# A change to a kernel

A Trainium2 kernel in Tile. Each change is traced through the code before it is run; then its result is given, and at the end why.

## The inputs

From the reference program:

~~~python
D_MODEL = 1024
BATCH = 1
SEQ = 2048
DEPTH = 1
CHUNK = 64
RWKV_HEADS = 16
RWKV_HEAD_DIM = 64
RWKV_WIDTH = RWKV_HEADS * RWKV_HEAD_DIM
DECAY_LORA = 64
ICLR_LORA = 64
S5_GROUPS = 32
S5_GROUP_DIM = 16
S5_WIDTH = S5_GROUPS * S5_GROUP_DIM
S5_STATE = 64
SHIFT_WIDTH = 3 * RWKV_WIDTH + DECAY_LORA + ICLR_LORA
IN_WIDTH = SHIFT_WIDTH + RWKV_WIDTH + 2 * S5_WIDTH + 2 * D_MODEL
SPLIT_POINTS = (SHIFT_WIDTH,
                SHIFT_WIDTH + RWKV_WIDTH,
                SHIFT_WIDTH + RWKV_WIDTH + S5_WIDTH,
                SHIFT_WIDTH + RWKV_WIDTH + 2 * S5_WIDTH,
                SHIFT_WIDTH + RWKV_WIDTH + 2 * S5_WIDTH + D_MODEL)
RWKV_SPLITS = (RWKV_WIDTH, 2 * RWKV_WIDTH, 3 * RWKV_WIDTH, 3 * RWKV_WIDTH + DECAY_LORA)
RMS_EPS = 1e-6
LNX_EPS = 64e-5
DT_MIN = 1e-3
DT_MAX = 1e-1
kernel_name = 'rwkv7_s5_gated_hybrid_block'
_first_inputs = setup_inputs
_narrow_inputs = setup_inputs
~~~

The reference program's inputs, by name, type and shape:

~~~text
x: float32 [1, 2048, 1024]
norm_g: float32 [1, 1024]
w_in: float32 [1, 1024, 7296]
mu_shift: float32 [1, 3200]
w0: float32 [1, 1024]
w_up: float32 [1, 64, 1024]
a0: float32 [1, 1024]
a_up: float32 [1, 64, 1024]
k_k: float32 [1, 1024]
k_a: float32 [1, 1024]
r_k: float32 [1, 16, 64]
lnx_g: float32 [1, 1024]
lnx_b: float32 [1, 1024]
lam_re: float32 [1, 32, 64]
lam_im: float32 [1, 32, 64]
log_dt: float32 [1, 32]
b_re: float32 [1, 32, 64, 16]
b_im: float32 [1, 32, 64, 16]
c_re: float32 [1, 32, 16, 64]
c_im: float32 [1, 32, 16, 64]
d_skip: float32 [1, 32, 16]
w_glu: float32 [1, 512, 1024]
b_glu: float32 [1, 1024]
p_a: float32 [1, 1024, 1024]
p_b: float32 [1, 512, 1024]
w_out: float32 [1, 1024, 1024]
final_g: float32 [1024]
~~~

## The kernel

This version passes the check below. Parts that the changes do not touch are left out, as marked.

~~~python
import math
from contextlib import ExitStack
import concourse.bass as bass
import concourse.tile as tile
from concourse import mybir
from concourse._compat import with_exitstack
from concourse.masks import make_identity
F32 = mybir.dt.float32
F32R = mybir.dt.float32r
AF = mybir.ActivationFunctionType
ALU = mybir.AluOpType
PSUM = bass.MemoryType.PSUM
DRAM = bass.MemoryType.DRAM
P = 128
T = 2048
D = 1024
NP = 8
TB = 512
NTB = T // TB
C = 64
NC = TB // C
G = 32
GB = 8
SC = 8
NCH = T // SC
EH = math.exp(-0.5)
MAGIC = 12582912.0
C1 = 6.28125
# ... lines 29 to 62 left out
):
    nc = tc.nc
    pe, dve, act, pool, sp = nc.tensor, nc.vector, nc.scalar, nc.gpsimd, nc.sync
    x = x[0]
    out = out[0]
    w_in, w_glu, p_a, p_b, w_out = w_in[0], w_glu[0], p_a[0], p_b[0], w_out[0]
    const = ctx.enter_context(tc.tile_pool(name="const", bufs=1))
    wp = ctx.enter_context(tc.tile_pool(name="wp", bufs=2))
    psg = ctx.enter_context(tc.tile_pool(name="psg", bufs=2, space=PSUM))
    psm = ctx.enter_context(tc.tile_pool(name="psm", bufs=3, space=PSUM))
    dram = ctx.enter_context(tc.tile_pool(name="dram", bufs=1, space=DRAM))
    def dtile(name, shape):
        return dram.tile(shape, F32, tag=name, name=name)
# ... lines 76 to 84 left out
    def ctile(name, shape, dt=F32):
        return const.tile(shape, dt, tag=name, name=name)
    ident = ctile("ident", [P, P])
    make_identity(nc, ident)
    cen = ctile("cen", [P, P])
    ones = ctile("ones", [P, P])
    pool.memset(ones, 0.0)
    for i in range(2):
        pool.memset(ones[64 * i:64 * i + 64, 64 * i:64 * i + 64], 1.0)
# ... lines 94 to 106 left out
    mhalf = ctile("mhalf", [P, 1])
# ... lines 108 to 110 left out
    prows = wp.tile([P, 4, P], F32, tag="raw", name="prows")[0:93, 0, :]
    o = 0
    for src, n in ((mu_shift, 25), (w0, 8), (a0, 8), (k_k, 8), (k_a, 8), (r_k, 8), (lnx_g, 8), (lnx_b, 8), (d_skip, 4), (b_glu, 8)):
# ... lines 114 to 116 left out
        sp.dma_start(out=prows[o:o + n, :], in_=s.rearrange("(n p) -> n p", p=P))
        o += n
    pps = psm.tile([P, 512], F32, tag="m", name="pps")
# ... lines 120 to 128 left out
    def mu(i):
        return prm[:, i:i + 1]
    def omm(i):
        return pd[:, i:i + 1]
    def col(base, i, tl=None):
        tl = prm if tl is None else tl
        return tl[:, base + i:base + i + 1]
    def load_w(src, nk, name):
        parts = []
        for a in range(0, nk, 4):
            raw = wp.tile([P, 4, P], F32, tag="raw", name=f"raw_{name}_{a}")
            sp.dma_start(out=raw, in_=src[a * P:(a + 4) * P, :].rearrange("(k p) c -> p k c", p=P))
            hi = wp.tile([P, 4, P], F32R, tag="whi", bufs=3, name=f"whi_{name}_{a}")
            lo = wp.tile([P, 4, P], F32R, tag="wlo", bufs=3, name=f"wlo_{name}_{a}")
            split(hi, lo, raw)
            parts.append((hi, lo))
        return parts
    def gemm_g(ps, w, xs, nk, n=2):
        xhi, xlo = xs
        for k in range(nk):
            hi, lo = w[k // 4]
            pe.matmul(ps, hi[:, k % 4, :], xhi[:, k, :], start=(k == 0), stop=False)
            pe.matmul(ps, hi[:, k % 4, :], xlo[:, k, :], start=False, stop=False)
            pe.matmul(ps, lo[:, k % 4, :], xhi[:, k, :], start=False, stop=(k == nk - 1))
            if k % n == n - 1:
                yield 3 * n
    def gemm(ps, w, xs, nk):
        for _ in gemm_g(ps, w, xs, nk):
            pass
    def split(hi, lo, src, scale=None):
        if scale is None:
            act.copy(hi, src)
            dve.tensor_tensor(out=lo, in0=src, in1=hi.bitcast(F32), op=ALU.subtract)
        else:
            act.activation(out=hi, in_=src, func=AF.Copy, scale=scale)
            dve.scalar_tensor_tensor(out=lo, in0=src, scalar=scale, in1=hi.bitcast(F32), op0=ALU.mult, op1=ALU.subtract)
    with ExitStack() as ph1:
        one = ph1.enter_context(tc.tile_pool(name="one", bufs=1))
        up = ph1.enter_context(tc.tile_pool(name="up", bufs=2))
        u1 = ph1.enter_context(tc.tile_pool(name="u1", bufs=1))
        zp = ph1.enter_context(tc.tile_pool(name="zp", bufs=3))
        sm = ph1.enter_context(tc.tile_pool(name="sm", bufs=3))
        hp = ph1.enter_context(tc.tile_pool(name="hp", bufs=2))
        pst = ph1.enter_context(tc.tile_pool(name="pst", bufs=2, space=PSUM))
        pso = ph1.enter_context(tc.tile_pool(name="pso", bufs=1, space=PSUM))
        drx = ph1.enter_context(tc.tile_pool(name="drx", bufs=2, space=DRAM))
        carry = one.tile([P, 25], F32, tag="carry", name="carry")
        pool.memset(carry, 0.0)
        ust = one.tile([P, NP, C], F32, tag="ust", name="ust")
        pool.memset(ust, 0.0)
        HS = (slice(0, 64), slice(64, 128))
        selr = one.tile([P, 4, 32], F32, tag="selr", name="selr")
# ... lines 181 to 184 left out
        scv = one.tile([P, 2], F32, tag="scv", name="scv")
# ... lines 186 to 189 left out
        def c3(t):
            return t.rearrange("p (c t) -> p c t", t=C)
        H, XW, XA, Z, GT, U = {}, {}, {}, {}, {}, {}
        def phase_a(tb):
            ngb = up.tile([P, D], F32, tag="BT", name=f"ngb{tb}")
            sp.dma_start(out=ngb, in_=norm_g[0].partition_broadcast(P))
            hhi = hp.tile([P, 8, TB], F32R, tag="hhi", name=f"hhi{tb}")
            hlo = hp.tile([P, 8, TB], F32R, tag="hlo", name=f"hlo{tb}")
            H[tb] = (hhi, hlo)
            for j in range(TB // P):
                t0 = tb * TB + j * P
                xf = u1.tile([P, D], F32, tag="IX", name=f"x_{tb}_{j}")
                sp.dma_start(out=xf, in_=x[t0:t0 + P, :])
                ht = up.tile([P, D], F32, tag="SU", name=f"h_{tb}_{j}")
                ss = sm.tile([P, 1], F32, tag="ss", name=f"ss_{tb}_{j}")
                act.activation(out=ht, in_=xf, func=AF.Square, accum_out=ss)
                dve.tensor_scalar(out=ss, in0=ss, scalar1=1.0 / D, scalar2=1e-6, op0=ALU.mult, op1=ALU.add)
                pool.tensor_tensor(out=ss, in0=ss, in1=mhalf, op=ALU.pow)
                dve.scalar_tensor_tensor(out=ht, in0=xf, scalar=ss, in1=ngb, op0=ALU.mult, op1=ALU.mult)
                for q in range(2):
                    ps = psm.tile([P, 4, P], F32, tag="m", name=f"tps_{tb}_{j}_{q}")
                    for i in range(4):
                        k = 4 * q + i
                        pe.transpose(ps[:, i, :], ht[:, k * P:(k + 1) * P], ident)
                    split(hhi[:, 4 * q:4 * q + 4, j * P:(j + 1) * P], hlo[:, 4 * q:4 * q + 4, j * P:(j + 1) * P], ps)
                yield 8
        def shift(ps, dst, ci):
            act.activation(out=dst, in_=ps, func=AF.Copy, scale=omm(ci))
            dve.scalar_tensor_tensor(out=dst[:, 1:TB], in0=ps[:, 0:TB - 1], scalar=mu(ci), in1=dst[:, 1:TB], op0=ALU.mult, op1=ALU.add)
            dve.scalar_tensor_tensor(out=dst[:, 0:1], in0=carry[:, ci:ci + 1], scalar=mu(ci), in1=dst[:, 0:1], op0=ALU.mult, op1=ALU.add)
            act.copy(carry[:, ci:ci + 1], ps[:, TB - 1:TB])
        def tile_gemm(src, tbs, name, fin):
            w = load_w(src, 8, name)
            for tb in tbs:
                ps = psg.tile([P, TB], F32, tag="g", name=f"p{name}_{tb}")
                yield from gemm_g(ps, w, H[tb], 8)
                fin(tb, ps)
        def lora(half):
            def fin(tb, ps):
                zl = u1.tile([P, TB], F32, tag="sq", bufs=2, name=f"zl{tb}")
                shift(ps, zl, 24)
                act.activation(out=zl[0:64], in_=zl[0:64], func=AF.Tanh)
                XW[tb] = hp.tile([P, TB], F32R, tag="xw", name=f"xw{tb}")
                XA[tb] = hp.tile([P, TB], F32R, tag="xa", name=f"xa{tb}")
                act.copy(XW[tb][0:64], zl[0:64])
                act.copy(XA[tb][64:128], zl[64:128])
                dve.tensor_tensor(out=XW[tb][64:128], in0=zl[0:64], in1=XW[tb][0:64].bitcast(F32), op=ALU.subtract)
                dve.tensor_tensor(out=XA[tb][0:64], in0=zl[64:128], in1=XA[tb][64:128].bitcast(F32), op=ALU.subtract)
            yield from tile_gemm(w_in[:, 3072:3200], (2 * half, 2 * half + 1), f"lora{half}", fin)
        def rkv(half, p):
            for i, key in enumerate(("r", "k", "v")):
                def fin(tb, ps):
                    dst = zp.tile([P, TB], F32, tag=key, bufs=4 if key == "v" else 3, name=f"z{key}{tb}_{p}")
                    shift(ps, dst, i * 8 + p)
                    Z[p, tb, key] = dst
                yield from tile_gemm(w_in[:, i * D + p * P:i * D + (p + 1) * P], (2 * half, 2 * half + 1), f"{key}{half}{p}", fin)
        base = {"u": 4224, "ga": 3200, "gb": 4736, "ma": 5248, "mb": 6272}
        def extra(half, kind, i):
            c0 = base[kind] + i * P
            def fin(tb, ps):
                nm = f"{kind}{i}_{tb}"
                t = u1.tile([P, TB], F32, tag="sq", bufs=2, name="ex" + nm)
                if kind == "gb" or kind == "ga":
                    act.activation(out=t, in_=ps, func=AF.Tanh, scale=0.5)
                    dve.scalar_tensor_tensor(out=t, in0=t, scalar=1.0, in1=ps, op0=ALU.add, op1=ALU.mult)
                    sp.dma_start(out=(gb_d if kind == "gb" else ga_d)[tb][i * P:(i + 1) * P, :], in_=t)
                elif kind == "u":
                    act.copy(t.rearrange("p (s c) -> p c s", s=SC), ps.rearrange("p (c s) -> p c s", s=SC))
                    sp.dma_start(out=us_d[i][:, :, tb * 64:(tb + 1) * 64], in_=t.rearrange("p (s c) -> p s c", s=SC))
                else:
                    act.activation(out=t, in_=ps, func=AF.Tanh, scale=0.5)
                    dst = sa_d if kind == "ma" else sb_d
                    sp.dma_start(out=dst[tb][i * P:(i + 1) * P, :], in_=t)
            yield from tile_gemm(w_in[:, c0:c0 + P], (2 * half, 2 * half + 1), f"{kind}{half}{i}", fin)
        def prep1(p, tb):
# ... lines 265 to 268 left out
            lraw = wp.tile([P, 2, P], F32, tag="lraw", bufs=1, name="lraw" + n)
# ... lines 270 to 272 left out
            lhi = wp.tile([P, 2, P], F32R, tag="lhi", bufs=1, name="lhi" + n)
            llo = wp.tile([P, P], F32R, tag="llo", bufs=1, name="llo" + n)
# ... lines 275 to 277 left out
            psi = psm.tile([P, TB], F32, tag="m", name="psi" + n)
            pe.matmul(psi, lhi[:, 1, :], xa, start=True, stop=False)
            pe.matmul(psi, llo[64:128, :], xa[64:128, :], start=False, stop=True)
            th = u1.tile([P, TB], F32, tag="tha", name="tha" + n)
            act.activation(out=th, in_=psi, func=AF.Tanh, bias=col(33, p, pd), scale=0.5)
            sq = u1.tile([P, TB], F32, tag="sq", bufs=2, name="sq" + n)
            act.activation(out=sq, in_=k, func=AF.Square, scale=col(41, p))
            u["sq"] = sq
            psw = psm.tile([P, TB], F32, tag="m", name="psw" + n)
            pe.matmul(psw, lhi[:, 0, :], xw, start=True, stop=False)
            pe.matmul(psw, llo[0:64, :], xw[0:64, :], start=False, stop=True)
            g = u1.tile([P, TB], F32, tag="G", name="G" + n)
# ... lines 290 to 292 left out
            eg = u1.tile([P, TB], F32, tag="eG", name="eG" + n)
            act.activation(out=eg, in_=g, func=AF.Exp)
            dec = sm.tile([P, NC, 1], F32, tag="dec", name="dec" + n)
# ... lines 296 to 298 left out
            kh = u1.tile([P, TB], F32, tag="kh", name="kh" + n)
            dve.tensor_scalar(out=kh, in0=th, scalar1=col(41, p, pd), scalar2=col(49, p, pd), op0=ALU.mult, op1=ALU.add)
            dve.tensor_tensor(out=kh, in0=k, in1=kh, op=ALU.mult)
            bk = u1.tile([P, NC, 3, C], F32, tag="BK", name="BK" + n)
# ... lines 303 to 306 left out
            ar = up.tile([P, NC, 2 * C], F32, tag="AR", bufs=3, name="AR" + n)
# ... lines 308 to 325 left out
        def post1(p, tb):
            n = f"_{p}_{tb}"
            u = U[p, tb]
            po = u["po"]
            y = u1.tile([P, TB], F32, tag="y", name="y" + n)
            act.copy(y, po)
            sq = u1.tile([P, TB], F32, tag="ysq", name="ysq" + n)
            act.activation(out=sq, in_=po, func=AF.Square)
            u["y"], u["ysq"] = y, sq
            gt = GT[p, tb] = u1.tile([P, TB], F32, tag="gt", name="gt" + n)
            sp.dma_start(out=gt, in_=ga_d[tb][p * P:(p + 1) * P, :])
        def sums(a, b, i):
            ps = psm.tile([P, TB], F32, tag="m", name=f"sums{i}")
            srcs = [(0, U[a]["sq"]), (1, U[a]["rk"])] if a else []
            if b:
                srcs.append((2, U[b]["ysq"]))
            lo_, hi_ = 32 * srcs[0][0], 32 * srcs[-1][0] + 32
            for q, t in srcs:
                pe.matmul(ps[32 * q:32 * q + 32, :], selr[:, q, :], t, start=True, stop=True)
            rows = u1.tile([P, TB], F32, tag="ysq", name=f"rows{i}")
            for q, _ in srcs:
                dve.tensor_copy(rows[32 * q:32 * q + 32], ps[32 * q:32 * q + 32]) if q != 1 else act.copy(rows[32:64], ps[32:64])
            sd = drx.tile([6, TB], F32, tag="sd", name=f"sd{i}")
            sd2 = drx.tile([4, TB], F32, tag="sd2", name=f"sd2{i}")
            for q, _ in srcs:
                sp.dma_start(out=sd[2 * q:2 * q + 2, :], in_=rows[34 * q:34 * q + 2, :])
            cmp_ = sm.tile([P, 16], F32, tag="cmp", name=f"cmp{i}")
            if a:
                sp.dma_start(out=cmp_[0:64], in_=sd[0:2].rearrange("r (a b) -> (r a) b", b=16))
            if b:
                sp.dma_start(out=cmp_[64:128], in_=sd[4:6].rearrange("r (a b) -> (r a) b", b=16))
            ps_ = slice(0 if a else 64, 128 if b else 64)
            dve.tensor_scalar(out=cmp_[ps_], in0=cmp_[ps_], scalar1=scv[ps_, 0:1], scalar2=scv[ps_, 1:2], op0=ALU.mult, op1=ALU.add)
            dve.tensor_scalar(out=cmp_[ps_], in0=cmp_[ps_], scalar1=1e-24, scalar2=None, op0=ALU.max)
            pool.tensor_tensor(out=cmp_[ps_], in0=cmp_[ps_], in1=mhalf[ps_].to_broadcast([ps_.stop - ps_.start, 16]), op=ALU.pow)
            if a:
                sp.dma_start(out=sd2[0:2].rearrange("r (a b) -> (r a) b", b=16), in_=cmp_[0:64])
            if b:
                sp.dma_start(out=sd2[2:4].rearrange("r (a b) -> (r a) b", b=16), in_=cmp_[64:128])
            if a:
                rn = u1.tile([P, TB], F32, tag="rn", name=f"rn{i}")
                rkb = up.tile([P, TB], F32, tag="rkv", bufs=3, name=f"rkb{i}")
                for h in range(2):
                    sp.dma_start(out=rkb[HS[h]], in_=sd[2 + h].partition_broadcast(64))
                    sp.dma_start(out=rn[HS[h]], in_=sd2[h].partition_broadcast(64))
                U[a]["rn"], U[a]["rkb"] = rn, rkb
            if b:
                rs = u1.tile([P, TB], F32, tag="ysq", name=f"rs{i}")
                for h in range(2):
                    sp.dma_start(out=rs[HS[h]], in_=sd2[2 + h].partition_broadcast(64))
                U[b]["rs"] = rs
        def post2(p, tb):
            n = f"_{p}_{tb}"
            u = U.pop((p, tb))
            y = u["y"]
            dve.scalar_tensor_tensor(out=y, in0=y, scalar=col(65, p), in1=u["rs"], op0=ALU.mult, op1=ALU.mult)
            dve.scalar_tensor_tensor(out=y, in0=u["rkv"], scalar=col(73, p), in1=y, op0=ALU.add, op1=ALU.add)
            dve.scalar_tensor_tensor(out=y, in0=y, scalar=0.5, in1=GT.pop((p, tb)), op0=ALU.mult, op1=ALU.mult)
            sp.dma_start(out=ya_d[tb][p * P:(p + 1) * P, :], in_=y)
        am = amask.rearrange("p a t -> p (a t)").unsqueeze(1).to_broadcast([P, 4, 2 * C])
        def prep2(p, tb):
# ... lines 387 to 389 left out
            at = up.tile([P, NC, 2, 2 * C], F32, tag="AT", name="AT" + n)
            ld = drx.tile([2, NC, 2, 32, 32], F32, tag="ld", name="ld" + n)
            for c2 in range(NC // 4):
                pas = [psm.tile([P, 4, 2 * C], F32, tag="m", name=f"A{n}_{c2}_{h}") for h in range(2)]
# ... lines 394 to 404 left out
            ix = u1.tile([P, 32, 32], F32, tag="IX", name="IX" + n)
# ... lines 406 to 408 left out
            bt = up.tile([P, NC, 2, C], F32, tag="BT", name="BT" + n)
            for h in range(2):
                pb = psm.tile([P, NC, C], F32, tag="m", name=f"pb{n}_{h}")
# ... lines 412 to 415 left out
            su = up.tile([P, NC, P], F32, tag="SU", name="SU" + n)
            u.update(su=su, at=at, bt=bt)
            pv = psm.tile([P, NC, C], F32, tag="m", name="pv" + n)
# ... lines 419 to 427 left out
            rf = u1.tile([P, 8, 32], F32, tag="RF", name="RF" + n)
            tm = u1.tile([P, 8, 32], F32, tag="TM", name="TM" + n)
# ... lines 430 to 440 left out
            rd = drx.tile([4, 2, NC, 2, 8, 32], F32, tag="rd", name="rd" + n)
            sp.dma_start(out=rd.rearrange("q h c b a t -> (q h c b) a t"), in_=rf)
            r64 = up.tile([P, NC, C], F32, tag="R64", name="R64" + n)
# ... lines 444 to 450 left out
            yield
            yield
            t11 = u1.tile([P, NC, 32], F32, tag="T11", name="T11" + n)
            zt = u1.tile([P, NC, 32], F32, tag="ZT", name="ZT" + n)
            for h in range(2):
                dve.transpose(t11[64 * h:64 * h + 32], r64[64 * h:64 * h + 32, :, 0:32])
            pz = psm.tile([P, TB], F32, tag="m", name="pz" + n)
# ... lines 458 to 466 left out
            pr = psm.tile([P, TB], F32, tag="m", name="pr" + n)
# ... lines 468 to 475 left out
        def scan(p, tb):
            n = f"_{p}_{tb}"
            u = U[p, tb]
            ar, at, r64, bt, decs, su = (u[k] for k in ("ar", "at", "r64", "bt", "dec", "su"))
            po = u["po"] = pso.tile([P, TB], F32, tag="o", name="po" + n)
            for c in range(NC):
                dec = decs[:, c, :]
                cur = su[:, c, :]
                px = pst.tile([P, 512], F32, tag="st", name=f"px{n}_{c}")
                for h in range(2):
                    pe.matmul(px[HS[h], 0:C], at[:, c, h, 0:C], cur[:, HS[h]], start=True, stop=True)
                oc = po[:, c * C:(c + 1) * C]
                for h in range(2):
                    pe.matmul(oc[HS[h]], cur[HS[h], HS[h]], ar[HS[h], c, C:2 * C], start=True, stop=False)
                us = sm.tile([P, C], F32, tag="us", name=f"us{n}_{c}")
                for h in range(2):
                    pool.tensor_scalar(out=us[HS[h]], in0=cur[HS[h], HS[h]], scalar1=dec[HS[h]], scalar2=None, op0=ALU.mult)
                rh = sm.tile([P, C], F32, tag="rh", name=f"rh{n}_{c}")
                dve.tensor_copy(rh, px[:, 0:C])
                yield
                pu = pst.tile([P, 512], F32, tag="st", name=f"pu{n}_{c}")
                for h in range(2):
                    pe.matmul(pu[HS[h], 0:C], r64[HS[h], c, :], rh[HS[h]], start=True, stop=True)
                dve.tensor_copy(cur[0:64, 0:64], pu[0:64, 0:C])
                act.copy(cur[64:128, 64:128], pu[64:128, 0:C])
                yield
                pn = pst.tile([P, 512], F32, tag="st", name=f"pn{n}_{c}")
                for h in range(2):
                    pe.matmul(pn[HS[h], 0:C], bt[:, c, h, :], cur[:, HS[h]], start=True, stop=True)
                for h in range(2):
                    if c + 1 < NC:
                        nxt = su[HS[h], c + 1, HS[h]]
                    elif tb % 2 == 0:
                        nxt = U[p, tb + 1]["su"][HS[h], 0, HS[h]]
                    else:
                        nxt = ust[HS[h], p, :]
                    dve.scalar_tensor_tensor(out=nxt, in0=pn[HS[h], 0:C], scalar=dec[HS[h]], in1=us[HS[h]], op0=ALU.mult, op1=ALU.add)
                for h in range(2):
                    pe.matmul(oc[HS[h]], cur[:, HS[h]], at[:, c, h, C:2 * C], start=False, stop=True)
                yield
        units = [(p, tb) for half in range(2) for p in range(NP) for tb in (2 * half, 2 * half + 1)]
        NU = len(units)
        def drain(g):
            for _ in g:
                pass
        def chain(gs):
            for g in gs:
                yield from g
        for half in range(2):
            exs = [("ga", 0), ("ga", 1)]
            rest = [("gb", i) for i in range(4)] + [("ma", i) for i in range(8)] + [("mb", i) for i in range(8)]
            for q in range(2, 8):
                exs += rest[:3] + [("ga", q)]
                rest = rest[3:]
            exs += rest
            ex = iter([("u", i) for i in range(4)] + exs)
            def extras(n):
                return [extra(half, *e) for e in [next(ex, None) for _ in range(n)] if e]
            L = units[16 * half:16 * half + 16]
            if half == 0:
                for tb in (2 * half, 2 * half + 1):
                    drain(phase_a(tb))
                drain(lora(half))
                drain(rkv(half, 0))
            p1 = prep1(*L[0])
            next(p1)
            sums(L[0], None, f"s0{half}")
            drain(chain(extras(2)))
            drain(p1)
            drain(rkv(half, 1))
            gm = chain(extras(2))
            p2 = prep2(*L[0])
            p1 = prep1(*L[1])
            next(p1)
            sums(L[1], None, f"s1{half}")
            for _ in range(16):
                next(p2, None)
                next(gm, None)
            drain(p2)
            drain(p1)
            drain(gm)
            for n in range(17):
                sc = scan(*L[n]) if n < 16 else iter(())
                p2 = prep2(*L[n + 1]) if n + 1 < 16 else iter(())
                if n < 12:
                    gs = extras(1 if n % 2 else 3)
                    if n % 2:
                        gs = [rkv(half, n // 2 + 2)] + gs
                elif n < 14:
                    gs = extras(2)
                elif half == 0 and n == 14:
                    gs = [phase_a(2), phase_a(3), lora(1)]
                elif half == 0 and n == 15:
                    gs = [rkv(1, 0)]
                else:
                    gs = []
                gm = chain(gs)
                a = L[n + 2] if n + 2 < 16 else None
                b = L[n - 1] if n >= 1 else None
                p1 = prep1(*a) if a else iter(())
                for slot in range(24):
# ... lines 577 to 579 left out
                    if slot < 19:
                        next(p2, None)
                    for _ in range(2 if slot % 2 else 1):
                        next(gm, None)
                    if slot in (2, 6, 14, 15, 16, 17, 18, 19):
                        next(p1, None)
                    if slot == 4 and (a or b):
                        sums(a, b, f"{half}{n}")
                    if slot == 16 and b:
                        post2(*b)
                drain(sc)
                drain(p2)
                drain(p1)
                drain(gm)
    with ExitStack() as ph2:
        one = ph2.enter_context(tc.tile_pool(name="s5one", bufs=1))
        sw = ph2.enter_context(tc.tile_pool(name="s5w", bufs=1))
        s2 = ph2.enter_context(tc.tile_pool(name="s5x", bufs=2))
        ya = ph2.enter_context(tc.tile_pool(name="ya", bufs=1))
        psx = ph2.enter_context(tc.tile_pool(name="psx", bufs=1, space=PSUM))
        psy = ph2.enter_context(tc.tile_pool(name="psy", bufs=2, space=PSUM))
        drs = ph2.enter_context(tc.tile_pool(name="drs", bufs=1, space=DRAM))
        def tt(o_, a, b, op, e=None):
            (e or dve).tensor_tensor(out=o_, in0=a, in1=b, op=op)
        MU, AD, SU = ALU.mult, ALU.add, ALU.subtract
        def st(name, shape=None):
            return one.tile(shape or [P, G], F32, tag=name, name=name)
# ... lines 607 to 611 left out
        for i, t_ in enumerate((lr, li)):
            ps = psm.tile([P, 512], F32, tag="m", name=f"lamps{i}")
            pe.transpose(ps[:, 0:G], lam[:, i].rearrange("g a p -> g (a p)"), ident[0:G, 0:G])
            dve.tensor_copy(t_, ps[:, 0:G])
        sp.dma_start(out=dt, in_=log_dt[0].partition_broadcast(P))
        act.activation(out=dt, in_=dt, func=AF.Exp)
        mag, ang, kq, t1, t2 = st("mag"), st("ang"), st("kq"), st("t1"), st("t2")
        tt(t1, lr, dt, MU)
        act.activation(out=mag, in_=t1, func=AF.Exp)
# ... lines 621 to 623 left out
        for cc in (C1, C2, C3):
# ... lines 625 to 638 left out
        def cmul(dr, di, ar_, ai_, br_, bi_, tmp, e=None):
            tt(dr, ar_, br_, MU, e)
            tt(tmp, ai_, bi_, MU, e)
            tt(dr, dr, tmp, SU, e)
            tt(di, ar_, bi_, MU, e)
            tt(tmp, ai_, br_, MU, e)
            tt(di, di, tmp, AD, e)
# ... lines 646 to 651 left out
        for _ in range(2):
            tt(rho, rho, rho, MU)
        er, ei = st("er"), st("ei")
        for _ in range(3):
# ... lines 656 to 674 left out
        for i, s in enumerate((c_re, c_im)):
            cr = s2.tile([P, 4, C], F32, tag="cload", name=f"cl{i}")
            sp.dma_start(out=cr, in_=s[0].rearrange("(a g) h p -> (g h) a p", a=4))
            for a in range(4):
                ps = psm.tile([P, 512], F32, tag="m", name=f"cps{i}_{a}")
# ... lines 680 to 690 left out
        for (t_, h_, s) in ((x1, 0, b_re), (x1, 1, b_im), (x2, 0, b_im), (x2, 1, b_re)):
# ... lines 692 to 696 left out
        def bc(f):
            return f.unsqueeze(2).to_broadcast([P, G, 16])
# ... lines 699 to 704 left out
        kd = drs.tile([G, 16, 15, 16], F32, tag="kd", name="kd")
# ... lines 706 to 709 left out
        def batch(b):
# ... lines 711 to 713 left out
            def pw(t_, lo_):
                return t_[:, lo_:lo_ + SC, gs].rearrange("p s g -> p g s").unsqueeze(3).to_broadcast(shp)
            def cf(t_):
                return t_[:, gs, :].unsqueeze(2).to_broadcast(shp)
            tmp = sw.tile([P, GB, SC, 16], F32, tag="tmp", name="tmp" + n)
            def comb(dst, a, lo_, c_a, c_b, op):
                tt(dst, pw(plr, lo_), cf(c_a), MU)
                tt(tmp, pw(pli, lo_), cf(c_b), MU)
                tt(dst, dst, tmp, op)
            i1 = sw.tile([P, GB, SC, 16], F32, tag="i1", name="i1" + n)
            i2 = sw.tile([P, GB, SC, 16], F32, tag="i2", name="i2" + n)
            o1 = sw.tile([P, GB, SC, 16], F32, tag="o1", name="o1" + n)
            o2 = sw.tile([P, GB, SC, 16], F32, tag="o2", name="o2" + n)
# ... lines 727 to 732 left out
            m1 = sw.tile([P, GB, P], F32, tag="m1", name="m1" + n)
            m2 = sw.tile([P, GB, P], F32, tag="m2", name="m2" + n)
            for src, dst in ((i1, m1), (i2, m2)):
                for q in range(2):
                    ps = psm.tile([P, 4, P], F32, tag="m", name=f"mps{n}_{q}")
# ... lines 738 to 740 left out
            kps = psm.tile([P, GB, 16], F32, tag="m", name="kps" + n)
            for g in range(GB):
                pe.matmul(kps[:, g, :], i1[:, g].rearrange("p s h -> p (s h)"), cst1[:, GB * b + g, :], start=True, stop=True)
            ks = sw.tile([P, GB, 16], F32, tag="ks", name="ks" + n)
# ... lines 745 to 747 left out
            tg = sw.tile([P, GB, P], F32, tag="tg", name="tg" + n)
# ... lines 749 to 752 left out
            ce = sw.tile([P, GB, NCH + 1], F32, tag="ce", name="ce" + n)
            se = sw.tile([P, GB, NCH + 1], F32, tag="se", name="se" + n)
            cs = s2.tile([P, GB, P], F32, tag="cs", name="cs" + n)
# ... lines 756 to 764 left out
            ur_ = sw.tile([P, GB, NCH], F32, tag="uR", name="uR" + n)
            for s in range(SC):
                sp.dma_start(out=ur_[16 * s:16 * s + 16], in_=us_d[b][:, SC - 1 - s, :].rearrange("(g h) c -> h g c", h=16))
            yr = sw.tile([P, GB, NCH], F32, tag="yR", name="yR" + n)
            for g in range(GB):
                px = psx.tile([P, 2, NCH], F32, tag="x", name=f"sx{n}_{g}")
                pe.matmul(px[:, 0, :], m1[:, g, :], ur_[:, g, :], start=True, stop=True)
                pe.matmul(px[:, 1, :], m2[:, g, :], ur_[:, g, :], start=True, stop=True)
                xa_ = s2.tile([P, NCH], F32, tag="xa", name=f"xa{n}_{g}")
                xb_ = s2.tile([P, NCH], F32, tag="xb", name=f"xb{n}_{g}")
# ... lines 775 to 777 left out
                pp = s2.tile([P, NCH + 1], F32, tag="pp", name=f"pp{n}_{g}")
# ... lines 779 to 783 left out
                py = psy.tile([P, 512], F32, tag="y", name=f"sy{n}_{g}")
# ... lines 785 to 790 left out
            yi = sw.tile([P, SC, NCH], F32, tag="yi", name="yi" + n)
            ui_ = sw.tile([P, SC, NCH], F32, tag="ui", name="ui" + n)
# ... lines 793 to 799 left out
            yo = sw.tile([P, NCH, SC], F32, tag="yo", name="yo" + n)
            dve.scalar_tensor_tensor(out=yo.rearrange("p c s -> p s c"), in0=ui_, scalar=1.0, in1=yi, op0=AD, op1=MU)
            sp.dma_start(out=ys_d[b], in_=yo.rearrange("p c s -> p (c s)"))
        def stage_a(tb):
            hi = ya.tile([P, 8, TB], F32R, tag="yhi", name=f"yhi{tb}")
            lo = ya.tile([P, 8, TB], F32R, tag="ylo", name=f"ylo{tb}")
            for q in range(4):
                raw = s2.tile([P, 8, P], F32, tag="yraw", name=f"yraw{tb}_{q}")
# ... lines 808 to 810 left out
            for m in range(8):
                w = load_w(p_a[:, m * P:(m + 1) * P], 8, f"pa{m}_{tb}")
                ps = psg.tile([P, TB], F32, tag="g", name=f"ppa{m}_{tb}")
                gemm(ps, w, (hi, lo), 8)
                sg = s2.tile([P, TB], F32, tag="sg", name=f"sg{m}_{tb}")
# ... lines 816 to 821 left out
    with ExitStack() as ph3:
        wo = ph3.enter_context(tc.tile_pool(name="wo", bufs=1))
        e2 = ph3.enter_context(tc.tile_pool(name="e2", bufs=2))
        e1 = ph3.enter_context(tc.tile_pool(name="e1", bufs=1))
        pso = ph3.enter_context(tc.tile_pool(name="psout", bufs=1, space=PSUM))
        fgb = wo.tile([P, D], F32, tag="fgb", name="fgb")
        sp.dma_start(out=fgb, in_=final_g.partition_broadcast(P))
        whi = wo.tile([P, 8, D], F32R, tag="wohi", name="wohi")
        wlo = wo.tile([P, 8, D], F32R, tag="wolo", name="wolo")
        for k in range(8):
            raw = e2.tile([P, 8, P], F32, tag="xres", name=f"woraw{k}")
# ... lines 833 to 835 left out
        for tb in range(NTB):
            hi = e1.tile([P, 4, TB], F32R, tag="yshi", name=f"yshi{tb}")
            lo = e1.tile([P, 4, TB], F32R, tag="yslo", name=f"yslo{tb}")
            for k in range(4):
                raw = e2.tile([P, TB], F32, tag="sgb", name=f"ysraw{tb}_{k}")
                sp.dma_start(out=raw, in_=ys_d[k][:, tb * TB:(tb + 1) * TB])
                split(hi[:, k, :], lo[:, k, :], raw, scale=0.5)
            gb = e1.tile([P, 4, TB], F32, tag="gbl", name=f"gbl{tb}")
            sp.dma_start(out=gb, in_=gb_d[tb].rearrange("(k p) t -> p k t", p=P))
            bhi = e1.tile([P, 4, TB], F32R, tag="ybhi", name=f"ybhi{tb}")
            blo = e1.tile([P, 4, TB], F32R, tag="yblo", name=f"yblo{tb}")
            for m in range(4):
                w = load_w(w_glu[:, 512 + m * P:512 + (m + 1) * P], 4, f"glu2{m}_{tb}")
                ps = psg.tile([P, TB], F32, tag="g", name=f"pg2{m}_{tb}")
                gemm(ps, w, (hi, lo), 4)
                th = e2.tile([P, TB], F32, tag="gth", name=f"g2th{m}_{tb}")
# ... lines 852 to 854 left out
                ps = psg.tile([P, TB], F32, tag="g", name=f"pg1{m}_{tb}")
# ... lines 856 to 858 left out
            mhi = e1.tile([P, 8, TB], F32R, tag="mhi", name=f"mhi{tb}")
            mlo = e1.tile([P, 8, TB], F32R, tag="mlo", name=f"mlo{tb}")
            for m in range(8):
                w = load_w(p_b[:, m * P:(m + 1) * P], 4, f"pb{m}_{tb}")
                ps = psg.tile([P, TB], F32, tag="g", name=f"ppb{m}_{tb}")
                gemm(ps, w, (bhi, blo), 4)
                sg = e2.tile([P, TB], F32, tag="sgb", name=f"sgb{m}_{tb}")
                sp.dma_start(out=sg, in_=sb_d[tb][m * P:(m + 1) * P, :])
                pa = e2.tile([P, TB], F32, tag="pal", name=f"pal{m}_{tb}")
# ... lines 868 to 871 left out
            for j in range(TB // P):
                t0 = tb * TB + j * P
                js = slice(j * P, (j + 1) * P)
                xt = e2.tile([P, D], F32, tag="xres", name=f"xres{tb}_{j}")
                sp.dma_start(out=xt, in_=x[t0:t0 + P, :])
                for q in range(2):
                    ps = pso.tile([P, TB], F32, tag=f"out{q}", name=f"pout{tb}_{j}_{q}")
# ... lines 879 to 884 left out
                sq = e2.tile([P, D], F32, tag="osq", name=f"osq{tb}_{j}")
                ss = e2.tile([P, 1], F32, tag="oss", name=f"oss{tb}_{j}")
# ... lines 887 to 891 left out
_INS = ['x', 'norm_g', 'w_in', 'mu_shift', 'w0', 'w_up', 'a0', 'a_up', 'k_k', 'k_a', 'r_k', 'lnx_g', 'lnx_b',
        'lam_re', 'lam_im', 'log_dt', 'b_re', 'b_im', 'c_re', 'c_im', 'd_skip', 'w_glu', 'b_glu', 'p_a', 'p_b',
        'w_out', 'final_g']
_OUTS = [((1, 2048, 1024), 'float32')]
def kernel(**inputs):
# ... lines 897 to 903 left out
    for name in _INS:
        a = _np.ascontiguousarray(inputs[name])
        arrays[f"in_{name}_dram"] = a
        args.append(nc.dram_tensor(f"in_{name}_dram", a.shape, _mybir.dt.from_np(a.dtype), kind="ExternalInput").ap())
    for i, (shape, dtype) in enumerate(_OUTS):
        dt = _mybir.dt.from_np(_np.dtype(dtype))
        args.append(nc.dram_tensor(f"out_{i}_dram", shape, dt, kind="ExternalOutput").ap())
# ... lines 911 to 916 left out
~~~

## The check

Each version is built for the chip and then run in the instruction-level simulator with its race detector on. The run must end, and the outputs must be finite and agree with the reference within bounds. A version can fail by a data race, a semaphore race, a deadlock, NaN or inf, wrong values, a read of memory that it has not written, or a refusal by the build. The simulator fills memory that was never written with NaN and refuses most reads of bytes that still belong to an earlier tile. Tile gives a tile its slot at its first write; tiles of one tag take their slots in the order in which the code first writes them, while other ready work may be reordered; a deadlock over slots is found when the kernel is built.

## Change 1, to the kernel above

~~~diff
--- before.py
+++ after.py
@@ -25,6 +25,8 @@
 NCH = T // SC
 EH = math.exp(-0.5)
 MAGIC = 12582912.0
+MANUAL = {mybir.EngineType.PE}
+RATE = 6.75
 C1 = 6.28125
 C2 = 0.0019350051879882812
 C3 = 2.0 * math.pi - C1 - C2
@@ -87,7 +89,7 @@
     ident = ctile("ident", [P, P])
     make_identity(nc, ident)
     cen = ctile("cen", [P, P])
-    ones = ctile("ones", [P, P])
+    ones = wp.tile([P, 4, P], F32, tag="raw", name="ones")[:, 0, :]
     pool.memset(ones, 0.0)
     for i in range(2):
         pool.memset(ones[64 * i:64 * i + 64, 64 * i:64 * i + 64], 1.0)
@@ -190,41 +192,70 @@
         def c3(t):
             return t.rearrange("p (c t) -> p c t", t=C)
         H, XW, XA, Z, GT, U = {}, {}, {}, {}, {}, {}
+        ngb = one.tile([P, D], F32, tag="ngb", name="ngb")
+        sp.dma_start(out=ngb, in_=norm_g[0].partition_broadcast(P))
         def phase_a(tb):
-            ngb = up.tile([P, D], F32, tag="BT", name=f"ngb{tb}")
-            sp.dma_start(out=ngb, in_=norm_g[0].partition_broadcast(P))
             hhi = hp.tile([P, 8, TB], F32R, tag="hhi", name=f"hhi{tb}")
             hlo = hp.tile([P, 8, TB], F32R, tag="hlo", name=f"hlo{tb}")
             H[tb] = (hhi, hlo)
             for j in range(TB // P):
                 t0 = tb * TB + j * P
-                xf = u1.tile([P, D], F32, tag="IX", name=f"x_{tb}_{j}")
-                sp.dma_start(out=xf, in_=x[t0:t0 + P, :])
-                ht = up.tile([P, D], F32, tag="SU", name=f"h_{tb}_{j}")
-                ss = sm.tile([P, 1], F32, tag="ss", name=f"ss_{tb}_{j}")
-                act.activation(out=ht, in_=xf, func=AF.Square, accum_out=ss)
-                dve.tensor_scalar(out=ss, in0=ss, scalar1=1.0 / D, scalar2=1e-6, op0=ALU.mult, op1=ALU.add)
-                pool.tensor_tensor(out=ss, in0=ss, in1=mhalf, op=ALU.pow)
-                dve.scalar_tensor_tensor(out=ht, in0=xf, scalar=ss, in1=ngb, op0=ALU.mult, op1=ALU.mult)
+                ss = sm.tile([P, 2], F32, tag="ss", name=f"ss_{tb}_{j}")
+                xs = []
+                for q in range(2):
+                    xf = wp.tile([P, 4, P], F32, tag="raw", name=f"x_{tb}_{j}_{q}").rearrange("p k c -> p (k c)")
+                    sp.dma_start(out=xf, in_=x[t0:t0 + P, 512 * q:512 * q + 512])
+                    xs.append(xf)
+                    junk = psm.tile([P, 512], F32, tag="m", name=f"junk_{tb}_{j}_{q}")
+                    act.activation(out=junk, in_=xf, func=AF.Square, accum_out=ss[:, q:q + 1])
+                dve.tensor_tensor(out=ss[:, 0:1], in0=ss[:, 0:1], in1=ss[:, 1:2], op=ALU.add)
+                dve.tensor_scalar(out=ss[:, 0:1], in0=ss[:, 0:1], scalar1=1.0 / D, scalar2=1e-6, op0=ALU.mult, op1=ALU.add)
+                pool.tensor_tensor(out=ss[:, 0:1], in0=ss[:, 0:1], in1=mhalf, op=ALU.pow)
+                for q in range(2):
+                    dve.scalar_tensor_tensor(out=xs[q], in0=xs[q], scalar=ss[:, 0:1], in1=ngb[:, 512 * q:512 * q + 512], op0=ALU.mult, op1=ALU.mult)
+                yield
                 for q in range(2):
                     ps = psm.tile([P, 4, P], F32, tag="m", name=f"tps_{tb}_{j}_{q}")
                     for i in range(4):
-                        k = 4 * q + i
-                        pe.transpose(ps[:, i, :], ht[:, k * P:(k + 1) * P], ident)
+                        pe.transpose(ps[:, i, :], xs[q][:, i * P:(i + 1) * P], ident)
                     split(hhi[:, 4 * q:4 * q + 4, j * P:(j + 1) * P], hlo[:, 4 * q:4 * q + 4, j * P:(j + 1) * P], ps)
-                yield 8
+                yield
         def shift(ps, dst, ci):
             act.activation(out=dst, in_=ps, func=AF.Copy, scale=omm(ci))
             dve.scalar_tensor_tensor(out=dst[:, 1:TB], in0=ps[:, 0:TB - 1], scalar=mu(ci), in1=dst[:, 1:TB], op0=ALU.mult, op1=ALU.add)
             dve.scalar_tensor_tensor(out=dst[:, 0:1], in0=carry[:, ci:ci + 1], scalar=mu(ci), in1=dst[:, 0:1], op0=ALU.mult, op1=ALU.add)
             act.copy(carry[:, ci:ci + 1], ps[:, TB - 1:TB])
-        def tile_gemm(src, tbs, name, fin):
-            w = load_w(src, 8, name)
-            for tb in tbs:
-                ps = psg.tile([P, TB], F32, tag="g", name=f"p{name}_{tb}")
-                yield from gemm_g(ps, w, H[tb], 8)
-                fin(tb, ps)
-        def lora(half):
+        class Job:
+            def __init__(self, src, tbs, name, fin):
+                self.src, self.tbs, self.name, self.fin, self.w = src, tbs, name, fin, None
+            def load(self):
+                if self.w is None:
+                    self.w = load_w(self.src, 8, self.name)
+            def run(self):
+                self.load()
+                pss = [psg.tile([P, TB], F32, tag="g", name=f"p{self.name}_{tb}") for tb in self.tbs]
+                for a, (hi, lo) in enumerate(self.w):
+                    for i, tb in enumerate(self.tbs):
+                        xhi, xlo = H[tb]
+                        ps = pss[i]
+                        for k in range(4):
+                            kk_ = 4 * a + k
+                            pe.matmul(ps, hi[:, k, :], xhi[:, kk_, :], start=(kk_ == 0), stop=False)
+                            pe.matmul(ps, hi[:, k, :], xlo[:, kk_, :], start=False, stop=False)
+                            pe.matmul(ps, lo[:, k, :], xhi[:, kk_, :], start=False, stop=(kk_ == 7))
+                            if k == 1:
+                                yield
+                        if a == 1:
+                            self.fin(tb, ps)
+                        yield
+        class Free:
+            def __init__(self, gen):
+                self.gen = gen
+            def load(self):
+                pass
+            def run(self):
+                yield from self.gen
+        def lora(tbs):
             def fin(tb, ps):
                 zl = u1.tile([P, TB], F32, tag="sq", bufs=2, name=f"zl{tb}")
                 shift(ps, zl, 24)
@@ -235,16 +266,18 @@
                 act.copy(XA[tb][64:128], zl[64:128])
                 dve.tensor_tensor(out=XW[tb][64:128], in0=zl[0:64], in1=XW[tb][0:64].bitcast(F32), op=ALU.subtract)
                 dve.tensor_tensor(out=XA[tb][0:64], in0=zl[64:128], in1=XA[tb][64:128].bitcast(F32), op=ALU.subtract)
-            yield from tile_gemm(w_in[:, 3072:3200], (2 * half, 2 * half + 1), f"lora{half}", fin)
-        def rkv(half, p):
+            return [Job(w_in[:, 3072:3200], tbs, f"lora{tbs[0]}", fin)]
+        def rkv(p, tbs):
+            jobs = []
             for i, key in enumerate(("r", "k", "v")):
-                def fin(tb, ps):
-                    dst = zp.tile([P, TB], F32, tag=key, bufs=4 if key == "v" else 3, name=f"z{key}{tb}_{p}")
+                def fin(tb, ps, i=i, key=key):
+                    dst = zp.tile([P, TB], F32, tag=key, name=f"z{key}{tb}_{p}")
                     shift(ps, dst, i * 8 + p)
                     Z[p, tb, key] = dst
-                yield from tile_gemm(w_in[:, i * D + p * P:i * D + (p + 1) * P], (2 * half, 2 * half + 1), f"{key}{half}{p}", fin)
+                jobs.append(Job(w_in[:, i * D + p * P:i * D + (p + 1) * P], tbs, f"{key}{p}{tbs[0]}", fin))
+            return jobs
         base = {"u": 4224, "ga": 3200, "gb": 4736, "ma": 5248, "mb": 6272}
-        def extra(half, kind, i):
+        def extra(kind, i, tbs):
             c0 = base[kind] + i * P
             def fin(tb, ps):
                 nm = f"{kind}{i}_{tb}"
@@ -260,7 +293,7 @@
                     act.activation(out=t, in_=ps, func=AF.Tanh, scale=0.5)
                     dst = sa_d if kind == "ma" else sb_d
                     sp.dma_start(out=dst[tb][i * P:(i + 1) * P, :], in_=t)
-            yield from tile_gemm(w_in[:, c0:c0 + P], (2 * half, 2 * half + 1), f"{kind}{half}{i}", fin)
+            return Job(w_in[:, c0:c0 + P], tbs, f"{kind}{i}{tbs[0]}", fin)
         def prep1(p, tb):
             n = f"_{p}_{tb}"
             r, k, v = Z[p, tb, "r"], Z[p, tb, "k"], Z.pop((p, tb, "v"))
@@ -450,8 +483,8 @@
             u["r64"] = r64
             yield
             yield
-            t11 = u1.tile([P, NC, 32], F32, tag="T11", name="T11" + n)
-            zt = u1.tile([P, NC, 32], F32, tag="ZT", name="ZT" + n)
+            t11 = u1.tile([P, NC, 32], F32, tag="TM", name="T11" + n)
+            zt = u1.tile([P, NC, 32], F32, tag="RF", name="ZT" + n)
             for h in range(2):
                 dve.transpose(t11[64 * h:64 * h + 32], r64[64 * h:64 * h + 32, :, 0:32])
             pz = psm.tile([P, TB], F32, tag="m", name="pz" + n)
@@ -518,79 +551,97 @@
         def drain(g):
             for _ in g:
                 pass
-        def chain(gs):
-            for g in gs:
-                yield from g
-        for half in range(2):
-            exs = [("ga", 0), ("ga", 1)]
-            rest = [("gb", i) for i in range(4)] + [("ma", i) for i in range(8)] + [("mb", i) for i in range(8)]
-            for q in range(2, 8):
-                exs += rest[:3] + [("ga", q)]
-                rest = rest[3:]
-            exs += rest
-            ex = iter([("u", i) for i in range(4)] + exs)
-            def extras(n):
-                return [extra(half, *e) for e in [next(ex, None) for _ in range(n)] if e]
-            L = units[16 * half:16 * half + 16]
-            if half == 0:
-                for tb in (2 * half, 2 * half + 1):
-                    drain(phase_a(tb))
-                drain(lora(half))
-                drain(rkv(half, 0))
-            p1 = prep1(*L[0])
+        exs = [("u", i) for i in range(4)] + [("ga", 0), ("gb", 0), ("ga", 1), ("gb", 1), ("gb", 2), ("gb", 3)]
+        rest = [("ma", i) for i in range(8)] + [("mb", i) for i in range(8)]
+        for q in range(2, 8):
+            exs += [("ga", q)] + rest[:2]
+            rest = rest[2:]
+        exs += rest
+        h0, h1 = (0, 1), (2, 3)
+        jobs = []
+        it = iter(exs)
+        def take(n, tbs):
+            return [extra(*next(it), tbs) for _ in range(n)]
+        pro = lora(h0) + rkv(0, h0)
+        pro2 = take(6, h0) + rkv(1, h0)
+        for q, ne in zip(range(2, 8), (3, 4, 4, 4, 4, 3)):
+            jobs += take(ne, h0) + rkv(q, h0)
+        xs = list(it)
+        jobs += [extra(*e, (0,)) for e in xs]
+        jobs += [Free(phase_a(2))] + [extra(*e, (1,)) for e in xs]
+        jobs += lora((2,)) + rkv(0, (2,)) + [Free(phase_a(3))] + lora((3,)) + rkv(0, (3,))
+        it = iter(exs)
+        for q, ne in zip(range(1, 8), (2, 4, 3, 4, 3, 4, 3)):
+            jobs += take(ne, h1) + rkv(q, h1)
+        jobs += take(len(list(exs)) - 23, h1)
+        def stream(js):
+            for i, j in enumerate(js):
+                j.load()
+                g = j.run()
+                first = True
+                for _ in g:
+                    if first and i + 1 < len(js):
+                        js[i + 1].load()
+                    first = False
+                    yield
+        with tc.manual_schedule(engines=MANUAL):
+            for tb in h0:
+                drain(phase_a(tb))
+            drain(stream(pro))
+            gm = stream(pro2)
+            p1 = prep1(*units[0])
             next(p1)
-            sums(L[0], None, f"s0{half}")
-            drain(chain(extras(2)))
+            next(p1)
+            sums(units[0], None, "s0")
+            for _ in range(18):
+                next(gm, None)
             drain(p1)
-            drain(rkv(half, 1))
-            gm = chain(extras(2))
-            p2 = prep2(*L[0])
-            p1 = prep1(*L[1])
-            next(p1)
-            sums(L[1], None, f"s1{half}")
-            for _ in range(16):
+            p1 = prep1(*units[1])
+            p2 = prep2(*units[0])
+            for i in range(32):
                 next(p2, None)
                 next(gm, None)
+                if i == 0 or i == 3:
+                    next(p1)
+                if i == 4:
+                    sums(units[1], None, "s1")
             drain(p2)
             drain(p1)
             drain(gm)
-            for n in range(17):
-                sc = scan(*L[n]) if n < 16 else iter(())
-                p2 = prep2(*L[n + 1]) if n + 1 < 16 else iter(())
-                if n < 12:
-                    gs = extras(1 if n % 2 else 3)
-                    if n % 2:
-                        gs = [rkv(half, n // 2 + 2)] + gs
-                elif n < 14:
-                    gs = extras(2)
-                elif half == 0 and n == 14:
-                    gs = [phase_a(2), phase_a(3), lora(1)]
-                elif half == 0 and n == 15:
-                    gs = [rkv(1, 0)]
+            gm = stream(jobs)
+            credit = 0.0
+            rate = RATE * 4 / 24
+            for n in range(NU + 1):
+                sc = scan(*units[n]) if n < NU else iter(())
+                p2 = prep2(*units[n + 1]) if n + 1 < NU else iter(())
+                a = units[n + 2] if n + 2 < NU else None
+                b = units[n - 1] if n >= 1 else None
+                if a:
+                    while (*a, "v") not in Z:
+                        next(gm)
+                    p1 = prep1(*a)
                 else:
-                    gs = []
-                gm = chain(gs)
-                a = L[n + 2] if n + 2 < 16 else None
-                b = L[n - 1] if n >= 1 else None
-                p1 = prep1(*a) if a else iter(())
+                    p1 = iter(())
                 for slot in range(24):
                     if slot == 0 and b:
                         post1(*b)
                     next(sc, None)
                     if slot < 19:
                         next(p2, None)
-                    for _ in range(2 if slot % 2 else 1):
+                    credit += rate
+                    while credit >= 1:
+                        credit -= 1
                         next(gm, None)
-                    if slot in (2, 6, 14, 15, 16, 17, 18, 19):
+                    if slot in (2, 4, 14, 15, 16, 17, 18, 19):
                         next(p1, None)
-                    if slot == 4 and (a or b):
-                        sums(a, b, f"{half}{n}")
+                    if slot == 5 and (a or b):
+                        sums(a, b, f"{n}")
                     if slot == 16 and b:
                         post2(*b)
                 drain(sc)
                 drain(p2)
                 drain(p1)
-                drain(gm)
+            drain(gm)
     with ExitStack() as ph2:
         one = ph2.enter_context(tc.tile_pool(name="s5one", bufs=1))
         sw = ph2.enter_context(tc.tile_pool(name="s5w", bufs=1))
@@ -614,10 +665,24 @@
             pe.transpose(ps[:, 0:G], lam[:, i].rearrange("g a p -> g (a p)"), ident[0:G, 0:G])
             dve.tensor_copy(t_, ps[:, 0:G])
         sp.dma_start(out=dt, in_=log_dt[0].partition_broadcast(P))
-        act.activation(out=dt, in_=dt, func=AF.Exp)
         mag, ang, kq, t1, t2 = st("mag"), st("ang"), st("kq"), st("t1"), st("t2")
+        ki = one.tile([P, G], mybir.dt.int32, tag="ki", name="ki")
+        def exp_(o_, i_):
+            dve.tensor_scalar(out=t2, in0=i_, scalar1=89.0, scalar2=-104.0, op0=ALU.min, op1=ALU.max)
+            dve.tensor_scalar(out=kq, in0=t2, scalar1=1.0 / math.log(2.0), scalar2=MAGIC, op0=MU, op1=AD)
+            dve.tensor_scalar(out=kq, in0=kq, scalar1=MAGIC, scalar2=None, op0=SU)
+            for cc in (2839.0 / 4096, math.log(2.0) - 2839.0 / 4096):
+                dve.scalar_tensor_tensor(out=t2, in0=kq, scalar=-cc, in1=t2, op0=MU, op1=AD)
+            dve.tensor_scalar(out=o_, in0=t2, scalar1=1.0 / math.factorial(8), scalar2=None, op0=MU)
+            for i in range(7, 0, -1):
+                dve.scalar_tensor_tensor(out=o_, in0=o_, scalar=1.0 / math.factorial(i), in1=t2, op0=AD, op1=MU)
+            dve.tensor_scalar(out=o_, in0=o_, scalar1=1.0, scalar2=None, op0=AD)
+            dve.tensor_scalar(out=kq, in0=kq, scalar1=-127.0, scalar2=128.0, op0=ALU.max, op1=ALU.min)
+            dve.tensor_scalar(out=ki, in0=kq, scalar1=127.0, scalar2=8388608.0, op0=AD, op1=MU)
+            tt(o_, o_, ki.bitcast(F32), MU)
+        exp_(dt, dt)
         tt(t1, lr, dt, MU)
-        act.activation(out=mag, in_=t1, func=AF.Exp)
+        exp_(mag, t1)
         tt(ang, li, dt, MU)
         dve.tensor_scalar(out=kq, in0=ang, scalar1=1.0 / (2 * math.pi), scalar2=MAGIC, op0=MU, op1=AD)
         dve.tensor_scalar(out=kq, in0=kq, scalar1=MAGIC, scalar2=None, op0=SU)
~~~

### Trace

1. Diff, hunk by hunk.
 - Constants `MANUAL`, `RATE = 6.75`.
 - `ones` moves from pool `const` to tag `raw` of `wp` (2 slots).
 - `ngb` moves from tag `BT` to its own tile in `one`; `phase_a` takes `xf` halves from `raw`, puts `junk` in `psm`, widens `ss` to 2 columns.
 - `Job`/`Free`: weight lookahead; two `psg` tiles per two-block job, halves interleaved.
 - `lora`, `rkv`, `extra` return jobs; tag `v` drops from 4 slots to 3.
 - `t11`/`zt` move to tags `TM`/`RF`.
 - One 33-trip loop under `manual_schedule` on PE; `prep1` nexts at slots 2, 4; `sums` at 5.
 - `exp_` replaces two ACT Exp calls; new int32 `ki`.

2. Space. Phase 1 per partition: `ones` −512, `ngb` +4096, one `v` slot −2048, `T11` −1024, `ZT` −1024: net −512 bytes, with `ss` possibly growing within padding. Phase 2 gains 128 for `ki`. PSUM stays at psg 2 + psm 3 + pst 2 + pso 1 = 8 banks.

3. `ones` in `raw`: `ones` and `prows` hold both slots; the next `raw` writer is `x_0_0_0`. Everything in set-up is traced before that, so setup readers release the slots. Printed code never names `ones` later. Closes.

4. `phase_a` operands: `junk` is fp32 PSUM written by ACT, which the Trainium skill allows with 4-byte dtypes. Both columns of `ss` are written by `accum_out=ss[:, q:q + 1]` before the add. GpSimd sees only SBUF. In-place scaling of `xs[q]` has identical in and out patterns. `ngb` is DMA-filled once before use. Sound.

5. Is a slot cycle possible in `raw`, since `stream` calls `js[i + 1].load()` at the first yield of `Free(phase_a(2))`, when both `x` halves hold `raw` and their transposes are traced later? The weight DMAs wait for those transposes. The transposes need `xs`, `ident` and a `psm` slot, none of which the waiting load supplies; the load is consumed only by the job after `Free`. PE order has nothing between that needs it. No cycle. `whi` (3 slots): the next job's second half waits for the current job's first half, whose matmuls need no later load.

6. PE is now in program order, so slots in tags `r`, `k`, `v` need counting. Rate is 6.75·4/24 = 1.125, so 27 steps per trip. A two-block job has 8 yields, with fins at steps 6 and 8. First p: three extras take 24 steps, so r4/r5 land at 30/32, v4/v5 at 46/48, all in trip 1 (28–54). v4 reuses v1 (`prep2` in trip 0). v5 reuses v2, read by `prep2(2)` in trip 1; step 48 is the 21st, in slot 18, after that slot's `next(p2)`.
 Middle: the 320th step ends q=7; v14/v15 at 318/320 in trip 11, while unit 14 is wanted at trip 12.

7. Second half. Tail `xs` has 32 − 28 = 4 entries: steps 321–336, phase_a(2) 337–344, block 1's four to 360, lora to 364, v16 at 376 (needed by 378), phase_a(3) to 384, v17 at 400 (needed by 405). v18 at 438 is wanted at 432; `while (*a, "v") not in Z` forces 6 steps. v20 at 494 against 492 forces 2. Tightest reuse: v27 at 648 (trip 23, slot 16) needs v24, and v31 at 752 (trip 27, slot 13) needs v28, both read by that trip's `prep2`. The printed `pv` stands before `rf` and before the two trailing yields, so an earlier slot is plausible, but `prep2` is partly left out and its yield count cannot be fixed. Even a late release stalls only an ACT write until a later job wants that PSUM slot.

8. `r` and `k`: r31 at 736 (trip 26, slot 23) needs r28, read by `prep1(28)`, whose last loop call is slot 19. Others have a whole trip to spare.

9. `H` has 2 slots: phase_a(2) follows all block-0 jobs, phase_a(3) all block-1 jobs. `XW[2]` at 364 (trip 13) follows `prep1` of unit 14 (trip 12); `XW[3]` at 388 (trip 14) follows unit 15's (trip 13). `carry` sees blocks 0,1,2,3 in order per column, and the `fin` defaults `i=i, key=key` bind the loop variables now that jobs run later.

10. Does `post1` read `ga_d` before the write is traced? Unit 16 is read at trip 17 slot 0, after 438 + 27 = 465 steps; `ga0` for block 2 is written at 462. Unit 18: 502 against 521. Unit 20: `ga2` by 560 against 575. Unit 22: 608 against 629. Unit 24: 656 against 683. Unit 30: `ga7` by 776 against 845. All covered, the first by three steps. Extras 23 + 9 = 32, so all outputs exist.

11. `sq` has 2 slots: `prep1` holds one from slot 2 to `sums` at slot 5. At most four stream steps intervene, giving at most two `ex` tiles. Even if the second waits for the sums matmul, the stream's PE work between is at most the next job's first block, whose bank the first fin freed, and the PE work of `scan` and `prep2` between reads no `ex` tile. No cycle.

12. `sums` after two `prep1` nexts: the earlier code called it after one, so `sq` and `rk` exist. Whether segment two wants `rn` lies in unprinted lines; previously it ran at slot 6, right after the DRAM round trip was issued, and both prologue places consistently use two nexts. Not decidable here; likewise `psm` tiles held across unprinted yields. `phase_a` and `sums` themselves hold none across a yield.

13. `t11`/`zt`: [P,8,32], the same size as `rf`/`tm`; `rf` has left through `rd` by then. A later use is unprinted.

14. `exp_`: `t2` is clamped from the input before `o_` is written, so `exp_(dt, dt)` is safe. Horner from 1/8! to 1 is right on |t| ≤ 0.35. `(kq+127)·2^23` is at most 255·2^23 < 2^31 and exact in fp32, so the VectorE fp32 path noted by the Trainium skill loses nothing. `kq` and `t2` are rewritten afterwards; `t1` is intact.

15. Scan hand-over: unit 15 writes `ust` in trip 15; `prep2` of unit 16 needs `ust` for p=0, written in trip 1. DRAM and SBUF dependencies remain tracked by tiles; only PE order is fixed.

16. No printed line yields a certain fault. The riskiest access is `post1`'s read of `ga_d[2]` at trip 17, closed by the forced steps of `while (*a, "v") not in Z`; the residual risk is a slot cycle under fixed PE order in unprinted `prep1`/`prep2` segments. The forecast is a pass.

Verdict before the run: it passes the check (chance of passing: 75 in 100).

### Result

The version passed the check.

## Why change 1 passed

A near version deadlocked:

~~~text
DeadlockException: Deadlock detected!
Tile ngb2_10628 (needed by I-10629, InstDMACopy from kernel.py::197) is waiting for a slot of tag 'BT' of pool 'up' (bufs=2); all of that tag's slots are held by BT_6_0_9582, BT_6_1_10308.
Tile lraw_0_3_12671 (needed by I-12672, InstDMACopy from kernel.py::300) is waiting for a slot of tag 'lraw' of pool 'wp' (bufs=1); all of that tag's slots are held by lraw_0_2_11953.
Tile whi_mb51_4_10850 (needed by I-10852, InstTensorCopy from kernel.py::162) is waiting for a slot of tag 'whi' of pool 'wp' (bufs=3); all of that tag's slots are held by whi_mb41_0_10656, whi_mb41_4_10662, whi_mb51_0_10844.
[cut]
~~~

From that version to this one (the hunks that bear on the fault; 3 others are left out):

~~~diff
--- before.py
+++ after.py
@@ -193,7 +193,7 @@
             return t.rearrange("p (c t) -> p c t", t=C)
         H, XW, XA, Z, GT, U = {}, {}, {}, {}, {}, {}
+        ngb = one.tile([P, D], F32, tag="ngb", name="ngb")
+        sp.dma_start(out=ngb, in_=norm_g[0].partition_broadcast(P))
         def phase_a(tb):
-            ngb = up.tile([P, D], F32, tag="BT", name=f"ngb{tb}")
-            sp.dma_start(out=ngb, in_=norm_g[0].partition_broadcast(P))
             hhi = hp.tile([P, 8, TB], F32R, tag="hhi", name=f"hhi{tb}")
             hlo = hp.tile([P, 8, TB], F32R, tag="hlo", name=f"hlo{tb}")
@@ -201,19 +201,24 @@
             for j in range(TB // P):
                 t0 = tb * TB + j * P
-                xf = u1.tile([P, D], F32, tag="IX", name=f"x_{tb}_{j}")
-                sp.dma_start(out=xf, in_=x[t0:t0 + P, :])
-                ht = up.tile([P, D], F32, tag="SU", name=f"h_{tb}_{j}")
-                ss = sm.tile([P, 1], F32, tag="ss", name=f"ss_{tb}_{j}")
-                act.activation(out=ht, in_=xf, func=AF.Square, accum_out=ss)
-                dve.tensor_scalar(out=ss, in0=ss, scalar1=1.0 / D, scalar2=1e-6, op0=ALU.mult, op1=ALU.add)
-                pool.tensor_tensor(out=ss, in0=ss, in1=mhalf, op=ALU.pow)
-                dve.scalar_tensor_tensor(out=ht, in0=xf, scalar=ss, in1=ngb, op0=ALU.mult, op1=ALU.mult)
+                ss = sm.tile([P, 2], F32, tag="ss", name=f"ss_{tb}_{j}")
+                xs = []
+                for q in range(2):
+                    xf = wp.tile([P, 4, P], F32, tag="raw", name=f"x_{tb}_{j}_{q}").rearrange("p k c -> p (k c)")
+                    sp.dma_start(out=xf, in_=x[t0:t0 + P, 512 * q:512 * q + 512])
+                    xs.append(xf)
+                    junk = psm.tile([P, 512], F32, tag="m", name=f"junk_{tb}_{j}_{q}")
+                    act.activation(out=junk, in_=xf, func=AF.Square, accum_out=ss[:, q:q + 1])
+                dve.tensor_tensor(out=ss[:, 0:1], in0=ss[:, 0:1], in1=ss[:, 1:2], op=ALU.add)
+                dve.tensor_scalar(out=ss[:, 0:1], in0=ss[:, 0:1], scalar1=1.0 / D, scalar2=1e-6, op0=ALU.mult, op1=ALU.add)
+                pool.tensor_tensor(out=ss[:, 0:1], in0=ss[:, 0:1], in1=mhalf, op=ALU.pow)
+                for q in range(2):
+                    dve.scalar_tensor_tensor(out=xs[q], in0=xs[q], scalar=ss[:, 0:1], in1=ngb[:, 512 * q:512 * q + 512], op0=ALU.mult, op1=ALU.mult)
+                yield
                 for q in range(2):
                     ps = psm.tile([P, 4, P], F32, tag="m", name=f"tps_{tb}_{j}_{q}")
                     for i in range(4):
-                        k = 4 * q + i
-                        pe.transpose(ps[:, i, :], ht[:, k * P:(k + 1) * P], ident)
+                        pe.transpose(ps[:, i, :], xs[q][:, i * P:(i + 1) * P], ident)
                     split(hhi[:, 4 * q:4 * q + 4, j * P:(j + 1) * P], hlo[:, 4 * q:4 * q + 4, j * P:(j + 1) * P], ps)
-                yield 8
+                yield
         def shift(ps, dst, ci):
             act.activation(out=dst, in_=ps, func=AF.Copy, scale=omm(ci))
~~~

The place most likely to break was `phase_a(2)`, now a `Free` job traced in mid-loop while `tc.manual_schedule(engines=MANUAL)` fixes PE's order. Its first step is 337, in the trip that scans `units[12]` = (6,0) and preps (6,1).

In the near version `ngb{tb}` took tag `BT` of `up`, `bufs=2`. The message shows `ngb2` waiting while `BT_6_0` and `BT_6_1` hold both slots. `BT_6_0` is freed only after the remaining `pn` matmuls of `scan`, which read `bt[:, c, h, :]`. On PE those are traced after transposes that need `ht`, hence `ngb2`: a cycle. The `lraw_0_3` and `whi_mb51_4` waits are likely downstream.

Now `ngb = one.tile(...)` is filled once before the loop. The halves `xs` use `raw`, whose earlier readers precede the transposes. `ht` has also left tag `SU`, which `su` of the same two units would likely have held the same way (not run). In Change 1's diff the moves of `ones`, `t11` and `zt` and the dropped `v` slot free 4608 bytes per partition for the 4096 of `ngb`.

The starting kernel also had `ngb` in `BT`; without manual PE order, scan matmuls could likely pass the transposes.

The rule, an engine in program order plus slots freed only by later work, comes from the code and message. The build found the deadlock, so nothing reached a chip.

The trace in hindsight. Step 5 decided it: the transposes need only `xs`, `ident` and a `psm` slot, so no later PE work is waited on. It never asked why `ngb` left `BT` or `ht` left `SU`, the risk that the near version met; step 4 only notes "DMA-filled once before use".

Step 8 is false in "Others have a whole trip to spare": r27 lands at step 632, the third of trip 23, slot 2, and reuses r24, whose `prep1` gets its last loop call at slot 19 of trip 22, seven slots earlier. Its conclusion stands.

Step 5 is too strong in "PE order has nothing between that needs it": in tag `raw` the halves `x_2_1_0` and `x_2_1_1` come after the looked-ahead load, so the later transposes of `phase_a(2)` wait for that load's `split`. That `split` needs only `whi` and `wlo` slots freed by earlier matmuls, so there is still no cycle.

Steps 3, 7, 11, 12 and 13 rest partly on left-out lines. The pass settles the doubts on the `v` slots, the second `prep1` segment before `sums`, and the `TM`/`RF` reuse.

To carry over. When work is moved into a stream under a fixed engine order, check every pool tag it borrows: if all slots are held by tiles whose last reader is traced on that engine after work that needs the waiting tile, the build deadlocks.
